# Two-layer trunk: differential attention, spatial gating, convolutional gated feed-forward, final norm

A Trainium2 kernel in Tile, and a series of changes to it. Each change is traced through the code, then its result is given.

The activations stay transposed in eight `hT` tiles, and each weight block and operand is split into a rounded high part and a low remainder, so that most products become three matmuls accumulated in PSUM. `block` loads weights two blocks ahead, and `next_block` hands them out in `specs` order. In the mixer half of a layer, generators yield matmul steps that `run` interleaves with a loop over 16 attention units, while `due` holds the work that reads each finished bank. There `Ordered` pins the calls made through it to code order on each engine; Tile adds the data dependencies and gives out the slots of each tag. The feed-forward half runs unpinned, with a three-tap convolution before the gating product.

## The inputs

The reference program's inputs, by name, type and shape:

~~~text
x: float32 [1, 512, 1024]
positions: int32 [1, 512]
attn_norm: float32 [2, 1024]
w_in: float32 [2, 1024, 2560]
sgu_v_norm: float32 [2, 512]
sgu_w_spatial: float32 [2, 4, 128, 128]
sgu_b_spatial: float32 [2, 4, 128]
lambda_q1: float32 [2, 64]
lambda_k1: float32 [2, 64]
lambda_q2: float32 [2, 64]
lambda_k2: float32 [2, 64]
subln_gain: float32 [2, 128]
w_out: float32 [2, 1024, 1024]
ffn_norm: float32 [2, 1024]
w_up: float32 [2, 1024, 5632]
conv_w: float32 [2, 3, 5632]
conv_b: float32 [2, 5632]
w_down: float32 [2, 2816, 1024]
final_norm: float32 [1024]
~~~

## The kernel

This version passes the check below.

~~~python
import math
from collections import deque
from contextlib import ExitStack
from functools import partial
import numpy as np
import concourse.bass as bass
import concourse.tile as tile
from concourse import mybir
from concourse._compat import with_exitstack
from concourse.masks import make_identity
F32 = mybir.dt.float32
F32R = mybir.dt.float32r
I32 = mybir.dt.int32
AF = mybir.ActivationFunctionType
ALU = mybir.AluOpType
PSUM = bass.MemoryType.PSUM
P = 128
S = 512
D = 1024
KD = D // P
NT = S // P
DEPTH = 2
D_SGU = 512
NG = 4
NH = 4
HD = 64
ROT = 16
HALF = ROT // 2
D_FF = 2816
NF = D_FF // P
EPS = 1e-6
THETA = 500000.0
FF_SPLIT = (12, 10)
HEAD_LATE = 6
MIX_AT = (9, 10, 12, 13)
NEG = -1e30
C_AN = 0
C_FN = C_AN + DEPTH * KD
C_LN = C_FN + DEPTH * KD
C_CW = C_LN + KD
C_CB = C_CW + DEPTH * 2 * NF * 3
C_SL = C_CB + DEPTH * 2 * NF
C_VN = C_SL + DEPTH
N_PAR = C_VN + DEPTH * NG
def _pieces():
    out, rest = [], 2.0 * math.pi
    for _ in range(4):
        e = math.floor(math.log2(rest))
        q = 2.0 ** (e - 11)
        c = math.floor(rest / q) * q
        out.append(c)
        rest -= c
    return out
TWO_PI = _pieces()
MAGIC = 1.5 * 2.0**23
@with_exitstack
def trunk(ctx: ExitStack, tc, a, out):
    nc = tc.nc
    pool = lambda name, bufs, **kw: ctx.enter_context(tc.tile_pool(name=name, bufs=bufs, **kw))
    cp = pool("cp", 1)
    wp = pool("wp", 3)
    sp = pool("sp", 43)
    ap_ = pool("ap", 2)
    tp = pool("tp", 12)
    sm = pool("sm", 6)
    lp = pool("lp", 1)
    ps_mm = pool("ps_mm", 4, space=PSUM)
    ps_sc = pool("ps_sc", 2, space=PSUM)
    ps_tr = pool("ps_tr", 2, space=PSUM)
    def slot(name):
        return sp.tile([P, S], F32R, tag="s", name=name)
    def fslot(name):
        return sp.tile([P, S], F32, tag="s", name=name)
    def tmp(name, n=S):
        return tp.tile([P, 514], F32, tag="t", name=name)[:, :n]
    def mm_bank(name):
        return ps_mm.tile([P, S], F32, tag="mm", name=name)
    def tr_bank(name):
        return ps_tr.tile([P, S], F32, tag="tr", name=name)
    pinned = [False]
    last = {}
    order = mybir.DependencyInfo(mybir.DependencyClass.NoSync, mybir.DependencyReason.DATA)
    def pin(i):
        if pinned[0]:
            i = i.ins
            if i.engine in last:
                tc.add_manual_dep(i, last[i.engine], order, reason="order")
            last[i.engine] = i.name
    class Ordered:
        def __init__(self, engine):
            self.engine = engine
        def __getattr__(self, op):
            return lambda *args, **kw: pin(getattr(self.engine, op)(*args, **kw))
    pe, act, dve, gps = Ordered(nc.tensor), Ordered(nc.scalar), Ordered(nc.vector), Ordered(nc.gpsimd)
    mm, transpose = pe.matmul, pe.transpose
    hT = [cp.tile([P, S], F32, tag=f"hT{m}", name=f"hT{m}") for m in range(KD)]
    par = cp.tile([P, N_PAR], F32, name="par")
    nc.scalar.dma_start(out=par[:, :C_CW], in_=a["par"][:, :C_CW])
    warm = cp.tile([P, 1], F32, name="warm")
    dve.memset(warm, 0.0)
    act.activation(warm, warm, AF.Sin)
    specs = []
    for l in range(DEPTH):
        specs += [a["w_in"][l, c] for c in range(20)]
        specs += [a["w_out"][l, c] for c in range(8)]
        for half in range(2):
            lo = 0 if half == 0 else FF_SPLIT[0] // 2
            hi = lo + FF_SPLIT[half] // 2
            specs += [a["w_up"][l, c] for c in range(4 * lo, 4 * hi)]
            for c in range(4):
                w = a["w_dn%d" % half][l, c]
                specs += [w[:, k * 256 : min(k + 4, FF_SPLIT[half]) * 256] for k in range(0, FF_SPLIT[half], 4)]
    loaded = []
    AHEAD = 2
    def block(i):
        while len(loaded) <= min(i + AHEAD, len(specs) - 1):
            j = len(loaded)
            n = specs[j].shape[-1]
            raw = wp.tile([P, 1024], F32, tag="raw", name=f"raw{j}", bufs=2)[:, :n]
            h = wp.tile([P, 1024], F32R, tag="wh", name=f"wh{j}")[:, :n]
            lo = wp.tile([P, 1024], F32R, tag="wl", name=f"wl{j}")[:, :n]
            if j < KD // 4:
                for k in range(4):
                    m = 4 * j + k
                    c = slice(k * 256, (k + 1) * 256)
                    nc.sync.dma_start(out=hT[m], in_=a["xT"][m])
                    nc.sync.dma_start(out=raw[:, c], in_=specs[j][:, c])
                    norm.scaled(m)
                    act.copy(h[:, c], raw[:, c])
                    dve.tensor_sub(lo[:, c], raw[:, c], h.bitcast(F32)[:, c])
                    norm.squared(m, m < 4)
            else:
                nc.sync.dma_start(out=raw, in_=specs[j])
                act.copy(h, raw)
                mixer = j % (len(specs) // DEPTH) < 28
                eng = gps if mixer and j > 4 or j % 3 == 1 else dve
                eng.tensor_sub(lo, raw, h.bitcast(F32))
            loaded.append((h, lo))
        return loaded[i]
    nxt = [0]
    def next_block():
        nxt[0] += 1
        return block(nxt[0] - 1)
    def feat_step(banks, x, w, col, first, last):
        (xh, xl), (h, lo) = x, w
        for j, b in enumerate(banks):
            c = slice(col + j * P, col + j * P + P)
            mm(b, h[:, c], xh, start=first, stop=False)
            mm(b, h[:, c], xl, start=False, stop=False)
            mm(b, lo[:, c], xh, start=False, stop=last)
    def feat_gemm(banks, xs):
        for k, x in enumerate(xs):
            if k % 4 == 0:
                w = next_block()
            feat_step(banks, x, w, k % 4 * 256, k == 0, k == len(xs) - 1)
            yield
    def tok_gemm(banks, xs):
        for k, (xh, xl) in enumerate(xs):
            if k % 4 == 0:
                h, lo = next_block()
            c = slice(k % 4 * 256, (k % 4 + 1) * 256)
            last = k == len(xs) - 1
            for t in range(NT):
                ts = slice(t * P, (t + 1) * P)
                o = banks[t // 2][:, t % 2 * 256 : t % 2 * 256 + 256]
                mm(o, xh[:, ts], h[:, c], start=k == 0 and t % 2 == 0, stop=False)
                mm(o, xh[:, ts], lo[:, c], start=False, stop=False)
                mm(o, xl[:, ts], h[:, c], start=False, stop=last and t % 2 == 1)
            yield
    def run(steps, n=None):
        for i, _ in enumerate(steps):
            if due:
                due.popleft()()
            if i + 1 == n:
                break
    due = deque()
    def nothing():
        pass
    def flush():
        while due:
            due.popleft()()
    ident = cp.tile([P, P], F32, name="ident")
    make_identity(nc, ident)
    mask = cp.tile([P, S], F32, name="mask")
    gps.memset(mask, 0.0)
    gps.affine_select(
        out=mask[:, S - P :], in_=mask[:, S - P :], compare_op=ALU.is_ge, fill=NEG,
        base=0, pattern=[[-1, P]], channel_multiplier=1,
    )
    CT = cp.tile([P, S], F32, name="CT")
    ST = cp.tile([P, S], F32, name="ST")
    wides = []
    def rotary_tables():
        W = NT * HALF
        posf = sm.tile([P, NT], F32, tag="posf", name="posf", bufs=1)
        v = nc.vector
        v.tensor_copy(posf, posi)
        T = lambda n: sm.tile([P, W], F32, tag=n, name=n, bufs=1)
        r = T("rr")
        v.tensor_tensor(
            out=r.rearrange("p (t f) -> p t f", f=HALF),
            in0=posf.unsqueeze(2).to_broadcast([P, NT, HALF]),
            in1=invf.unsqueeze(1).to_broadcast([P, NT, HALF]),
            op=ALU.mult,
        )
        def turns(name, unit):
            k = T(name)
            v.tensor_scalar(k, r, 1.0 / (2.0 * math.pi) / unit, MAGIC, op0=ALU.mult, op1=ALU.add)
            v.tensor_scalar(k, k, MAGIC, unit, op0=ALU.subtract, op1=ALU.mult)
            return k
        def less(k, c):
            v.scalar_tensor_tensor(r, k, -TWO_PI[c], r, op0=ALU.mult, op1=ALU.add)
        k1 = turns("k1", 2.0**24)
        less(k1, 0)
        less(k1, 1)
        k2 = turns("k2", 2.0**12)
        less(k2, 0)
        less(k1, 2)
        less(k2, 1)
        k3 = turns("k3", 1.0)
        less(k3, 0)
        less(k3, 1)
        less(k2, 2)
        less(k3, 2)
        less(k1, 3)
        less(k2, 3)
        v.tensor_scalar(r, r, math.pi, -math.pi, op0=ALU.min, op1=ALU.max)
        cs = T("cs")
        v.tensor_scalar(cs, r, -1.0, None, op0=ALU.mult)
        v.tensor_tensor(out=cs, in0=cs, in1=r, op=ALU.max)
        v.tensor_scalar(cs, cs, -1.0, math.pi / 2, op0=ALU.mult, op1=ALU.add)
        sn = T("sn")
        nc.scalar.activation(sn, r, AF.Sin)
        nc.scalar.activation(cs, cs, AF.Sin)
        for nm, src, dst, fill in (("c", cs, CT, 1.0), ("s", sn, ST, 0.0)):
            wide = tp.tile([P, 514], F32, tag="t", name=f"wide{nm}")[:, :S]
            nc.gpsimd.memset(wide, fill)
            w5 = wide.rearrange("p (t c x f) -> p t c x f", t=NT, c=2, f=HALF)
            s3 = src.rearrange("p (t f) -> p t f", f=HALF)
            for c in range(2):
                if nm == "c":
                    v.tensor_copy(w5[:, :, c, 0, :], s3)
                else:
                    v.tensor_scalar(w5[:, :, c, 0, :], s3, -1.0, None, op0=ALU.mult)
                v.tensor_copy(w5[:, :, c, 1, :], s3)
            wides.append((nm, wide, dst))
    def rotary_turn():
        for nm, wide, dst in wides:
            bank = tr_bank(f"rot{nm}")
            for t in range(NT):
                transpose(bank[:, t * P : (t + 1) * P], wide[:, t * P : (t + 1) * P], ident)
            dve.tensor_copy(dst, bank)
    SHUF = [(i + HALF if i < HALF else i - HALF if i < ROT else i) for i in range(32)]
    def rsqrt(x, n, name):
        y = sm.tile([P, n], F32, tag=f"rs{n}", name=name, bufs=4)
        t = sm.tile([P, n], F32, tag=f"rt{n}", name=f"{name}t", bufs=2)
        v = nc.vector
        v.tensor_scalar(y.bitcast(I32), x.bitcast(I32), -0.5, 1597463007.0, op0=ALU.mult, op1=ALU.add)
        v.tensor_scalar(x, x, -0.5, None, op0=ALU.mult)
        for _ in range(3):
            v.tensor_mul(t, x, y)
            v.tensor_mul(t, t, y)
            v.scalar_tensor_tensor(y, t, 1.5, y, op0=ALU.add, op1=ALU.mult)
        return y
    class Norm:
        def __init__(self, tag, gcol, keep=False):
            self.tag, self.gcol, self.keep = tag, gcol, keep
            self.acc = lp.tile([P, S], F32, tag="acc", name=f"acc_{tag}", bufs=1)
            self.parts = []
        def feed(self, m):
            self.scaled(m)
            self.squared(m)
        def scaled(self, m):
            g = par[:, self.gcol + m : self.gcol + m + 1]
            if self.keep:
                hg = fslot(f"hg{m}_{self.tag}")
                act.activation(hg, hT[m], AF.Identity, scale=g)
                self.parts.append(hg)
            else:
                h = slot(f"gh{m}_{self.tag}")
                lo = slot(f"gl{m}_{self.tag}")
                act.activation(h, hT[m], AF.Identity, scale=g)
                dve.scalar_tensor_tensor(lo, hT[m], g, h.bitcast(F32), op0=ALU.mult, op1=ALU.subtract)
                self.parts.append((h, lo))
        def squared(self, m, on_pool=False):
            sq = self.acc if m == 0 else tmp(f"sq{m}_{self.tag}")
            if on_pool:
                gps.tensor_mul(sq, hT[m], hT[m])
            else:
                act.activation(sq, hT[m], AF.Square)
            if m > 0:
                (dve if m == KD - 1 else gps).tensor_add(self.acc, self.acc, sq)
        def sums(self):
            bank = tr_bank(f"ss_{self.tag}")
            for t in range(NT):
                transpose(bank[:, t * P : (t + 1) * P], self.acc[:, t * P : (t + 1) * P], ident)
            ss = sm.tile([P, NT], F32, tag="ss", name=f"ss_{self.tag}", bufs=2)
            dve.reduce_sum(ss, bank.rearrange("p (t d) -> p t d", t=NT), axis=mybir.AxisListType.X)
            nc.vector.tensor_scalar(ss, ss, 1.0 / D, EPS, op0=ALU.mult, op1=ALU.add)
            self.rcol = rsqrt(ss, NT, f"rcol_{self.tag}")
        def rows(self):
            rb = tr_bank(f"sr_{self.tag}")
            for t in range(NT):
                transpose(
                    rb[:, t * P : (t + 1) * P], self.rcol[:, t : t + 1].to_broadcast([P, P]), ident
                )
            self.rstd = lp.tile([P, S], F32, tag="rstd", name=f"rstd_{self.tag}")
            nc.scalar.copy(self.rstd, rb)
    def split(name, src, eng=None):
        h, lo = slot(f"{name}h"), slot(f"{name}l")
        act.copy(h, src)
        (eng or dve).tensor_sub(lo, src, h.bitcast(F32))
        return h, lo
    posi = sm.tile([P, NT], I32, tag="posi", name="posi", bufs=1)
    nc.scalar.dma_start(out=posi, in_=a["pos"])
    invf = sm.tile([P, HALF], F32, tag="invf", name="invf", bufs=1)
    nc.scalar.dma_start(out=invf, in_=a["invf"].partition_broadcast(P))
    norm = Norm("a0", C_AN)
    block(0)
    rotary_tables()
    nc.sync.dma_start(out=par[:, C_CW:], in_=a["par"][:, C_CW:])
    for l in range(DEPTH):
        lam_init = 0.8 - 0.6 * float(np.exp(-0.3 * l))
        xs = norm.parts
        lamv = tmp(f"lamv{l}", 4 * HD).rearrange("p (v d) -> p v d", d=HD)
        nc.sync.dma_start(out=lamv, in_=a["lam"][l].rearrange("(v d) -> v d", d=HD).partition_broadcast(P))
        bsb = lp.tile([P, NG, P], F32, tag="bsb", name=f"bsb{l}")
        nc.sync.dma_start(out=bsb, in_=a["b_s"][l].partition_broadcast(P))
        wsp = tmp(f"wsp{l}").rearrange("p (g q) -> p g q", g=NG)
        nc.sync.dma_start(out=wsp, in_=a["w_sT"][l])
        def small():
            lpr = sm.tile([P, 2, HD], F32, tag="lpr", name=f"lpr{l}", bufs=1)
            dve.tensor_mul(lpr, lamv[:, 0::2, :], lamv[:, 1::2, :])
            lsum = sm.tile([P, 2], F32, tag="lsum", name=f"lsum{l}", bufs=1)
            dve.reduce_sum(lsum, lpr, axis=mybir.AxisListType.X)
            act.activation(lsum, lsum, AF.Exp)
            nlam = sm.tile([P, 1], F32, tag="nlam", name=f"nlam{l}", bufs=2)
            dve.tensor_sub(nlam, lsum[:, 1:2], lsum[:, 0:1])
            dve.tensor_scalar(nlam, nlam, -lam_init, None, op0=ALU.add)
            sgain = sm.tile([P, 1], F32, tag="sgain", name=f"sgain{l}", bufs=2)
            dve.tensor_scalar(sgain, par[:, C_SL + l : C_SL + l + 1], 1.0 - lam_init, None, op0=ALU.mult)
            return nlam, sgain
        ws_h = lp.tile([P, NG, P], F32R, tag="wsh", name=f"wsh{l}")
        ws_l = lp.tile([P, NG, P], F32R, tag="wsl", name=f"wsl{l}")
        def spatial():
            gps.affine_select(
                out=wsp, in_=wsp, compare_op=ALU.is_ge, fill=0.0, base=0,
                pattern=[[0, NG], [1, P]], channel_multiplier=-1,
            )
            act.copy(ws_h, wsp)
            gps.tensor_sub(ws_l, wsp, ws_h.bitcast(F32))
        qs, ks = [None] * NH, [None] * NH
        va = [lp.tile([P, NH, 2, P], F32R, tag=f"va{t}", name=f"va{t}_{l}") for t in range(NT)]
        scale = HD**-0.5
        def rope(banks, store, at, name):
            t1, sh = [None, None], [None, None]
            def turn(j):
                sh[j] = tmp(f"{name}{l}_{at + j}sh")
                dve.stream_shuffle(sh[j], banks[j], SHUF)
                t1[j] = tmp(f"{name}{l}_{at + j}t1")
                dve.tensor_mul(t1[j], banks[j], Cr)
                gps.tensor_mul(sh[j], sh[j], Sr)
                gps.tensor_add(t1[j], t1[j], sh[j])
            def part(j):
                store[at + j] = split(f"{name}{l}_{at + j}", t1[j])
            due.extend([partial(turn, 0), partial(turn, 1), partial(part, 0), partial(part, 1)])
        def queries(hp):
            banks = [mm_bank(f"q{2 * hp + j}_{l}") for j in range(2)]
            yield from feat_gemm(banks, xs)
            rope(banks, qs, 2 * hp, "q")
        def keys(hp):
            banks = [mm_bank(f"k{2 * hp + j}_{l}") for j in range(2)]
            yield from feat_gemm(banks, xs)
            rope(banks, ks, 2 * hp, "k")
        def values(hp):
            banks = [mm_bank(f"va{b}_{hp}_{l}") for b in range(2)]
            yield from tok_gemm(banks, xs)
            def view(t):
                src = banks[t // 2][:, t % 2 * 256 : t % 2 * 256 + 256].rearrange("p (h d) -> p h d", h=2)
                return src, va[t][:, 2 * hp : 2 * hp + 2], norm.rcol[:, t : t + 1]
            def high(t):
                src, dst, r = view(t)
                act.activation(dst[:, :, 0], src, AF.Identity, scale=r)
            def low(t):
                src, dst, r = view(t)
                dve.scalar_tensor_tensor(
                    dst[:, :, 1], src, r, dst.bitcast(F32)[:, :, 0], op0=ALU.mult, op1=ALU.subtract
                )
            due.extend([
                lambda: (high(0), high(1)), lambda: (low(0), low(1), high(2), high(3)), lambda: (low(2), low(3)),
            ])
        vg, us, ya, ys = [None] * 2, [None] * NG, [None] * NH, [None] * NG
        def gate_values(gp):
            banks = [mm_bank(f"vs{b}_{gp}_{l}") for b in range(2)]
            yield from tok_gemm(banks, xs)
            gs = sm.tile([P, 8], F32, tag="gs", name=f"gs{l}_{gp}", bufs=2)
            vts, sqs = [None] * 2, [None] * 2
            r = []
            def gelu(b):
                vts[b] = tmp(f"vs{l}_{gp}_{b}")
                for x in range(2):
                    c = slice(x * 256, x * 256 + 256)
                    t = 2 * b + x
                    act.activation(vts[b][:, c], banks[b][:, c], AF.Gelu_apprx_tanh, scale=norm.rcol[:, t : t + 1])
            def square(b):
                sqs[b] = tmp(f"vq{l}_{gp}_{b}")
                act.activation(sqs[b], vts[b], AF.Square)
            def sums():
                for b in range(2):
                    dve.reduce_sum(
                        gs[:, 4 * b : 4 * b + 4], sqs[b].rearrange("p (x d) -> p x d", d=P), axis=mybir.AxisListType.X
                    )
                nc.vector.tensor_scalar(gs, gs, 1.0 / P, EPS, op0=ALU.mult, op1=ALU.add)
                r.append(rsqrt(gs, 8, f"gr{l}_{gp}"))
            def normed(b):
                v3 = vts[b].rearrange("p (x d) -> p x d", d=P)
                rb = r[0][:, 4 * b : 4 * b + 4].unsqueeze(2).to_broadcast([P, 4, P])
                dve.tensor_tensor(out=v3, in0=v3, in1=rb, op=ALU.mult)
            def parts():
                vg[gp] = [split(f"vg{l}_{gp}_{b}", vts[b]) for b in range(2)]
            due.extend([
                partial(gelu, 0), partial(gelu, 1), lambda: (square(0), square(1)), sums, nothing, nothing,
                lambda: (normed(0), normed(1)), parts,
            ])
        def gates(c):
            banks = [mm_bank(f"u{2 * c + j}_{l}") for j in range(2)]
            yield from feat_gemm(banks, xs)
            def one(j):
                us[2 * c + j] = fslot(f"u{2 * c + j}_{l}")
                dve.tensor_mul(us[2 * c + j], banks[j], norm.rstd)
            due.extend([partial(one, 0), partial(one, 1)])
        def gelu(g):
            act.activation(us[g], us[g], AF.Gelu_apprx_tanh)
        def mix(g):
            bm = mm_bank(f"mx{l}_{g}")
            for t in range(NT):
                osl = bm[:, t * P : (t + 1) * P]
                vh, vl = vg[g // 2][t // 2]
                o = (t % 2 * 2 + g % 2) * P
                vsl = slice(o, o + P)
                mm(osl, vh[:, vsl], ws_h[:, g, :], start=True, stop=False)
                mm(osl, vh[:, vsl], ws_l[:, g, :], start=False, stop=False)
                mm(osl, vl[:, vsl], ws_h[:, g, :], start=False, stop=True)
            def biased():
                ys[g] = fslot(f"y{l}_{g}")
                dve.scalar_tensor_tensor(
                    ys[g].rearrange("p (c q) -> p c q", c=NT),
                    bm.rearrange("p (c q) -> p c q", c=NT),
                    par[:, C_VN + l * NG + g : C_VN + l * NG + g + 1],
                    bsb[:, g, :].unsqueeze(1).to_broadcast([P, NT, P]),
                    op0=ALU.mult, op1=ALU.add,
                )
            return biased
        def gated(g):
            dve.tensor_mul(ys[g], ys[g], us[g])
            ys[g] = split(f"ys{l}_{g}", ys[g])
        class Head:
            def __init__(self, h):
                self.o = tmp(f"o{l}_{h}")
                self.esum = sm.tile([P, 2, NT], F32, tag="esum", name=f"esum{l}_{h}")
                self.ssq = sm.tile([P, NT], F32, tag="ssq", name=f"ssq{l}_{h}")
        class Unit:
            def __init__(self, h, qt, head):
                self.h, self.qt, self.n, self.head = h, qt, (qt + 1) * P, head
                self.name = f"{l}_{h}_{qt}"
            def scores(self):
                (qh, ql), (kh, kl) = qs[self.h], ks[self.h]
                n = self.n
                qsl = slice(n - P, n)
                bk = [ps_sc.tile([P, S], F32, tag="sc", name=f"sc{self.name}_{c}") for c in range(2)]
                for x, y, st, en in ((qh, kh, True, False), (qh, kl, False, False), (ql, kh, False, True)):
                    for c in range(2):
                        rows = slice(c * HD, (c + 1) * HD)
                        mm(bk[c][:, :n], x[rows, qsl], y[rows, :n], start=st, stop=en)
                self.mn = sm.tile([P, 2], F32, tag="mn", name=f"mn{self.name}")
                self.p = [tmp(f"s{self.name}_{c}") for c in range(2)]
                for c in range(2):
                    dve.tensor_tensor_reduce(
                        out=self.p[c][:, :n], in0=bk[c][:, :n], in1=mask[:, S - n :], op0=ALU.add, op1=ALU.min,
                        scale=-scale, scalar=3e38, accum_out=self.mn[:, c : c + 1],
                    )
            def exps(self):
                n, qt = self.n, self.qt
                for c in range(2):
                    p = self.p[c][:, :n]
                    act.activation(
                        p, p, AF.Exp, bias=self.mn[:, c : c + 1], scale=-1.0,
                        accum_out=self.head.esum[:, c, qt : qt + 1],
                    )
            def difference(self):
                n, qt = self.n, self.qt
                e0, e1 = [self.head.esum[:, c, qt : qt + 1] for c in range(2)]
                p0, p1 = [self.p[c][:, :n] for c in range(2)]
                cf = sm.tile([P, 2], F32, tag="cf", name=f"cf{self.name}")
                nc.vector.reciprocal(cf[:, 0:1], e1)
                nc.vector.scalar_tensor_tensor(cf[:, 1:2], e0, cf[:, 0:1], nlam, op0=ALU.mult, op1=ALU.mult)
                dve.scalar_tensor_tensor(p0, p1, cf[:, 1:2], p0, op0=ALU.mult, op1=ALU.add)
            def turn(self):
                self.bt = tr_bank(f"at{self.name}")
                for kt in range(self.qt + 1):
                    ksl = slice(kt * P, (kt + 1) * P)
                    transpose(self.bt[:, ksl], self.p[0][:, ksl], ident)
            def high(self):
                n = self.n
                self.a = [ap_.tile([P, S], F32R, tag=f"aT{x}", name=f"aT{x}{self.name}") for x in "hl"]
                act.copy(self.a[0][:, :n], self.bt[:, :n])
            def low(self):
                n = self.n
                ah, al = self.a
                dve.tensor_sub(al[:, :n], self.bt[:, :n], ah.bitcast(F32)[:, :n])
            def values(self):
                ah, al = self.a
                qt = self.qt
                self.bo = tr_bank(f"av{self.name}")
                for kt in range(qt + 1):
                    ksl = slice(kt * P, (kt + 1) * P)
                    v = va[kt][:, self.h]
                    mm(self.bo[:, : 2 * P], ah[:, ksl], v.rearrange("p x d -> p (x d)"), start=kt == 0, stop=False)
                    mm(self.bo[:, :P], al[:, ksl], v[:, 0], start=False, stop=kt == qt)
                self.o = self.head.o[:, qt * P : (qt + 1) * P]
            def out(self):
                dve.reduce_sum(self.o, self.bo[:, : 2 * P].rearrange("p (x d) -> p d x", x=2), axis=mybir.AxisListType.X)
            def out_square(self):
                sq = sm.tile([P, P], F32, tag="osq", name=f"osq{self.name}", bufs=2)
                act.activation(sq, self.o, AF.Square, accum_out=self.head.ssq[:, self.qt : self.qt + 1])
            def out_rms(self):
                v, ssq = nc.vector, self.head.ssq
                r0 = sm.tile([P, NT], F32, tag="r0", name=f"r0{self.name}")
                v.reciprocal(r0, self.head.esum[:, 0])
                v.tensor_mul(ssq, ssq, r0)
                v.tensor_mul(ssq, ssq, r0)
                v.tensor_scalar(ssq, ssq, 1.0 / P, EPS, op0=ALU.mult, op1=ALU.add)
                self.r = rsqrt(ssq, NT, f"or{self.name}")
                v.tensor_mul(self.r, self.r, r0)
            def out_norm(self):
                o3 = self.head.o.rearrange("p (t d) -> p t d", t=NT)
                dve.tensor_tensor(out=o3, in0=o3, in1=self.r.unsqueeze(2).to_broadcast([P, NT, P]), op=ALU.mult)
            def out_turn(self):
                self.bt = (mm_bank if self.h < 2 else tr_bank)(f"ot{self.name}")
                for t in range(NT):
                    transpose(self.bt[:, t * P : (t + 1) * P], self.head.o[:, t * P : (t + 1) * P], ident)
            def out_high(self):
                yh, yl = ya[self.h] = slot(f"yah{self.name}"), slot(f"yal{self.name}")
                act.activation(yh, self.bt, AF.Identity, scale=sgain)
            def out_low(self):
                yh, yl = ya[self.h]
                dve.scalar_tensor_tensor(yl, self.bt, sgain, yh.bitcast(F32), op0=ALU.mult, op1=ALU.subtract)
        def products():
            yield from gate_values(0)
            yield from queries(0)
            yield from gate_values(1)
            yield from keys(0)
            yield from values(0)
            yield from queries(1)
            yield from keys(1)
            yield from values(1)
            yield from gates(0)
            yield from gates(1)
            yield from project()
        pairs = []
        def project():
            pairs.extend([mm_bank(f"wo{2 * c + j}_{l}") for j in range(2)] for c in range(2))
            for k0 in range(0, KD, 2):
                w = next_block()
                for c in range(2):
                    for k in (k0, k0 + 1):
                        x = [ya[0], ya[1], ya[2], ys[0], ys[1], ys[2], ys[3], ya[3]][k]
                        feat_step(pairs[c], x, w, (2 * c + k - k0) * 256, k == 0, k == KD - 1)
                        yield
        pinned[0] = True
        last.clear()
        steps = products()
        run(steps, 8)
        due.extend([nothing, nothing])
        run(steps, 2)
        norm.sums()
        run(steps, 3)
        norm.rows()
        run(steps, 2)
        if l == 0:
            rotary_turn()
        Cr, Sr = fslot(f"Cr{l}"), fslot(f"Sr{l}")
        dve.tensor_mul(Cr, CT, norm.rstd)
        dve.tensor_mul(Sr, ST, norm.rstd)
        run(steps, 13)
        spatial()
        run(steps, 12)
        nlam, sgain = small()
        todo = [(h, qt) for h in range(NH) for qt in range(NT)]
        units = []
        biased = []
        def at(i):
            return units[i] if 0 <= i < len(units) else None
        for i in range(len(todo) + 2):
            u0 = None
            u1, u2, u3 = at(i - 1), at(i - 2), at(i - 3)
            ot = at(i - HEAD_LATE)
            if ot and ot.qt < NT - 1:
                ot = None
            if ot:
                ot.out_turn()
                ot.out_high()
            if u3:
                u3.out()
            if biased:
                biased.pop()()
            if i < len(todo):
                h, qt = todo[i]
                if qt == 0:
                    head = Head(h)
                units.append(Unit(h, qt, head))
                u0 = units[i]
                u0.scores()
            if ot:
                ot.out_low()
            run(steps, 1)
            if u1:
                u1.turn()
            if u0:
                u0.exps()
            elif i == len(todo):
                gelu(0)
                gelu(1)
            if u3:
                u3.out_square()
                if u3.qt == NT - 1:
                    u3.out_rms()
            run(steps, 1)
            if u1:
                u1.high()
            if u0:
                u0.difference()
            if u1:
                u1.low()
            n3 = at(i - 4)
            if n3 and n3.qt == NT - 1:
                n3.out_norm()
            if u2:
                u2.values()
            if i in MIX_AT:
                biased.append(mix(MIX_AT.index(i)))
            if i < 8:
                run(steps, 1)
            if i == len(todo):
                gated(0)
                gelu(2)
                gelu(3)
        end = units[-1]
        end.out()
        run(steps, 1)
        gated(1)
        end.out_square()
        end.out_rms()
        run(steps, 2)
        gated(2)
        run(steps, 2)
        end.out_norm()
        gated(3)
        run(steps, 1)
        end.out_turn()
        end.out_high()
        end.out_low()
        run(steps)
        flush()
        mixed = [ya[0], ya[1], ya[2], ys[0], ys[1], ys[2], ys[3], ya[3]]
        norm = Norm(f"f{l}", C_FN + l * KD)
        def residual(c, banks):
            for j in range(2):
                m = 2 * c + j
                dve.tensor_add(hT[m], banks[j], hT[m])
                norm.feed(m)
        for c in range(2):
            residual(c, pairs[c])
        for c in range(2, 4):
            banks = [mm_bank(f"wo{2 * c + j}_{l}") for j in range(2)]
            run(feat_gemm(banks, mixed))
            residual(c, banks)
        pinned[0] = False
        xs = norm.parts
        def conv(bank, f, name):
            u = tmp(f"up_{name}", S + 2)
            gps.memset(u[:, 0:2], 0.0)
            dve.tensor_mul(u[:, 2:], bank, norm.rstd)
            w = lambda j: par[:, C_CW + (l * 2 * NF + f) * 3 + j :][:, 0:1]
            b = par[:, C_CB + l * 2 * NF + f :][:, 0:1]
            c = tmp(name)
            act.activation(c, u[:, 0:S], AF.Identity, scale=w(0), bias=b)
            for j in (1, 2):
                dve.scalar_tensor_tensor(c, u[:, j : j + S], w(j), c, op0=ALU.mult, op1=ALU.add)
            return c
        f0 = 0
        last_layer = l == DEPTH - 1
        for half in range(2):
            nf = FF_SPLIT[half]
            acts = []
            for pr in range(nf // 2):
                f = f0 + 2 * pr
                gb = [mm_bank(f"g{f + j}_{l}") for j in range(2)]
                steps = feat_gemm(gb, xs)
                vb = [mm_bank(f"v{f + j}_{l}") for j in range(2)]
                more = feat_gemm(vb, xs)
                if half == 0 and pr == 0:
                    run(steps, 6)
                    norm.sums()
                    run(steps)
                    run(more, 1)
                    norm.rows()
                run(steps)
                gs = []
                for j in range(2):
                    c = conv(gb[j], f + j, f"cg{l}_{f + j}")
                    act.activation(c, c, AF.Silu)
                    gs.append(c)
                run(more)
                for j in range(2):
                    c = conv(vb[j], NF + f + j, f"cv{l}_{f + j}")
                    dve.tensor_mul(c, c, gs[j])
                    acts.append(split(f"ac{l}_{f + j}", c, gps))
            f0 += nf
            if half == 1:
                norm = Norm(f"a{l + 1}", C_LN if last_layer else C_AN + (l + 1) * KD, keep=last_layer)
            for c in range(4):
                banks = [mm_bank(f"dn{half}_{2 * c + j}_{l}") for j in range(2)]
                run(feat_gemm(banks, acts))
                for j in range(2):
                    m = 2 * c + j
                    dve.tensor_add(hT[m], banks[j], hT[m])
                    if half == 1:
                        norm.feed(m)
    norm.sums()
    norm.rows()
    for m in range(KD):
        y = norm.parts[m]
        (gps if m % 3 == 2 else nc.vector).tensor_mul(y, y, norm.rstd)
        nc.sync.dma_start(out=out[m], in_=y)
def _block(w, c0, n, k0, nk):
    b = w[k0 * P : (k0 + nk) * P, c0 : c0 + n].reshape(nk, P, n)
    return b.transpose(1, 0, 2).reshape(P, nk * n)
def _feat(w, c0):
    return [_block(w, c0, 256, k, 4) for k in range(0, KD, 4)]
def _cols(v):
    return v.reshape(v.shape[0] // P, P, *v.shape[1:]).swapaxes(0, 1)
def _layout(i):
    w_in, w_up, w_dn, w_out = i["w_in"], i["w_up"], i["w_down"], i["w_out"]
    o_v, o_q, o_k, o_a = 512, 1024, 1536, 2048
    win, wup, wd0, wd1, wout = [], [], [], [], []
    n0, n1 = FF_SPLIT
    for l in range(DEPTH):
        w = w_in[l]
        win.append([b for c in (o_v, o_q, o_v + 256, o_k, o_a, o_q + 256, o_k + 256, o_a + 256, 0, 256) for b in _feat(w, c)])
        wo = w_out[l].reshape(KD, P, D)[[4, 5, 6, 0, 1, 2, 3, 7]].reshape(D, D)
        part = lambda c, k, n: _block(wo, 256 * c, 256, k, n)
        both = lambda k: np.concatenate([part(0, k, 2), part(1, k, 2)], axis=1)
        wout.append([both(k) for k in (0, 2, 4, 6)] + [b for c in (2, 3) for b in _feat(wo, 256 * c)])
        wup.append([b for c in range(NF // 2) for o in (0, D_FF) for b in _feat(w_up[l], o + 256 * c)])
        wd0.append([_block(w_dn[l], 256 * c, 256, 0, n0) for c in range(4)])
        wd1.append([_block(w_dn[l], 256 * c, 256, n0, n1) for c in range(4)])
    par = np.concatenate(
        [_cols(i["attn_norm"][l]) for l in range(DEPTH)]
        + [_cols(i["ffn_norm"][l]) for l in range(DEPTH)]
        + [_cols(i["final_norm"])]
        + [_cols(np.ascontiguousarray(i["conv_w"][l].T)).reshape(P, -1) for l in range(DEPTH)]
        + [_cols(i["conv_b"][l]) for l in range(DEPTH)]
        + [i["subln_gain"].T]
        + [_cols(i["sgu_v_norm"][l]) for l in range(DEPTH)],
        axis=1,
    )
    lam = np.stack([i["lambda_q1"], i["lambda_k1"], i["lambda_q2"], i["lambda_k2"]], axis=1)
    invf = (THETA ** (-np.arange(0, ROT, 2, dtype=np.float64) / ROT)).astype(np.float32)
    return {
        "xT": i["x"][0].T.reshape(KD, P, S),
        "pos": i["positions"][0].reshape(NT, P).T,
        "invf": invf,
        "par": par,
        "lam": lam.reshape(DEPTH, 4 * HD),
        "b_s": i["sgu_b_spatial"].reshape(DEPTH, NG * P),
        "w_sT": i["sgu_w_spatial"].transpose(0, 3, 1, 2),
        "w_in": np.array(win), "w_out": np.array(wout), "w_up": np.array(wup),
        "w_dn0": np.array(wd0), "w_dn1": np.array(wd1),
    }
def kernel(**inputs):
    import concourse.bacc as _bacc
    from concourse.bass_utils import run_bass_kernel_spmd as _run
    nc = _bacc.Bacc("TRN2", target_bir_lowering=False, num_devices=1)
    arrays, aps = {}, {}
    for name, v in _layout({k: np.asarray(v) for k, v in inputs.items()}).items():
        v = np.ascontiguousarray(v)
        arrays[f"in_{name}"] = v
        aps[name] = nc.dram_tensor(f"in_{name}", v.shape, mybir.dt.from_np(v.dtype), kind="ExternalInput").ap()
    out = nc.dram_tensor("out_0", (KD, P, S), F32, kind="ExternalOutput").ap()
    with tile.TileContext(nc) as tc:
        trunk(tc, aps, out)
    r = _run(nc, [arrays], core_ids=[0])
    got = np.asarray(r.results[0]["out_0"])
    return np.ascontiguousarray(got.reshape(D, S).T).reshape(1, S, D)
~~~

## The check

Each version is built for the chip and then run in the instruction-level simulator with its race detector on. The run must end, and the outputs must be finite and agree with the reference within bounds. A version can fail by a data race (a PSUM bank conflict among them), a semaphore race, a deadlock, NaN or inf, wrong values, a read of memory that it has not written, or a refusal by the build. The simulator fills memory that was never written with NaN and refuses most reads of bytes that still belong to an earlier tile. Tile gives a tile its slot at its first write; tiles of one tag take their slots in the order in which the code first writes them, while other ready work may be reordered; a deadlock over slots is found when the kernel is built.

## Change 1, to the kernel above

~~~diff
--- before.py
+++ after.py
@@ -32,7 +32,7 @@
 THETA = 500000.0
 FF_SPLIT = (12, 10)
 HEAD_LATE = 6
-MIX_AT = (9, 10, 12, 13)
+MIX_AT = (8, 9, 13, 14)
 NEG = -1e30
 C_AN = 0
 C_FN = C_AN + DEPTH * KD
@@ -697,13 +697,10 @@
                 f = f0 + 2 * pr
                 gb = [mm_bank(f"g{f + j}_{l}") for j in range(2)]
                 steps = feat_gemm(gb, xs)
-                vb = [mm_bank(f"v{f + j}_{l}") for j in range(2)]
-                more = feat_gemm(vb, xs)
                 if half == 0 and pr == 0:
                     run(steps, 6)
                     norm.sums()
                     run(steps)
-                    run(more, 1)
                     norm.rows()
                 run(steps)
                 gs = []
@@ -711,7 +708,8 @@
                     c = conv(gb[j], f + j, f"cg{l}_{f + j}")
                     act.activation(c, c, AF.Silu)
                     gs.append(c)
-                run(more)
+                vb = [mm_bank(f"v{f + j}_{l}") for j in range(2)]
+                run(feat_gemm(vb, xs))
                 for j in range(2):
                     c = conv(vb[j], NF + f + j, f"cv{l}_{f + j}")
                     dve.tensor_mul(c, c, gs[j])
~~~

The change sets `MIX_AT` to (8, 9, 13, 14) and creates `vb` and runs its whole product only after the gate convolutions. Two things are to be checked: whether `next_block` still hands gate and value products their blocks in `specs` order, and whether each `mix` bank, and each `out_turn` bank of heads 0 and 1, finds one of four `ps_mm` slots without waiting on work ordered behind its own first write.

`_layout` builds `wup` per pair of tiles with `for o in (0, D_FF) for b in _feat(...)`: two gate blocks, then two value blocks. `run(steps)` draws the gate pair's two blocks, and `run(feat_gemm(vb, xs))` draws the next two before the following pair begins. `next_block` follows `specs`.

The mixer part runs 40 steps before the unit loop and 24 in trips 0 to 7. Trip 8 runs steps 65 and 66, which open the two `gates(0)` banks and finish reading only the first `values(1)` bank. `mix(0)` now ends trip 8 and takes that freed slot, so four of four `ps_mm` slots are held.

`ot.out_turn()` at the top of trip 9 needs a fifth. The second `values(1)` bank is read by `low(2), low(3)` at step 67, pinned behind `ot.out_low()`. The gate banks are read at steps 73 and 74, after matmuls pinned behind `out_turn`. The mix bank is read by `biased`, whose `ys[g]` of tag "s" must be first written after `yh` of the same tag, and `out_high` writes `yh` from the bank of `out_turn`. No slot can come free, so the schedule is stuck.

Verdict: it deadlocks.

Result: the version deadlocked.

~~~text
DeadlockException: Deadlock detected!
Tile bsb1_4995 (needed by I-4996, InstDMACopy from kernel.py::328) is waiting for a slot of tag 'bsb' of pool 'lp' (bufs=1); all of that tag's slots are held by bsb0_260.
Tile raw21_1873 (needed by I-1876, InstDMACopy from kernel.py::133) is waiting for a slot of tag 'raw' of pool 'wp' (bufs=2); all of that tag's slots are held by raw19_1618, raw20_1740.
Tile ot0_0_3_1527 (needed by I-1528, InstMatmult from kernel.py::93) is waiting for a slot of tag 'mm' of pool 'ps_mm' (bufs=4); all of that tag's slots are held by mx0_0_1514, u0_0_1464, u1_0_1465, va1_1_0_1214.
If the tiles on a line above must be live at the same time, raise bufs= for their tag or give some of them another tag.
  line 789, in kernel: with tile.TileContext(nc) as tc:
~~~

## Change 2, to the kernel above

~~~diff
--- before.py
+++ after.py
@@ -31,8 +31,8 @@
 EPS = 1e-6
 THETA = 500000.0
 FF_SPLIT = (12, 10)
-HEAD_LATE = 6
-MIX_AT = (9, 10, 12, 13)
+HEAD_LATE = 5
+MIX_AT = (9, 11, 13, 15)
 NEG = -1e30
 C_AN = 0
 C_FN = C_AN + DEPTH * KD
@@ -133,7 +133,7 @@
                 nc.sync.dma_start(out=raw, in_=specs[j])
                 act.copy(h, raw)
                 mixer = j % (len(specs) // DEPTH) < 28
-                eng = gps if mixer and j > 4 or j % 3 == 1 else dve
+                eng = gps if mixer or j % 3 == 1 else dve
                 eng.tensor_sub(lo, raw, h.bitcast(F32))
             loaded.append((h, lo))
         return loaded[i]
@@ -193,7 +193,7 @@
     def rotary_tables():
         W = NT * HALF
         posf = sm.tile([P, NT], F32, tag="posf", name="posf", bufs=1)
-        v = nc.vector
+        v = dve
         v.tensor_copy(posf, posi)
         T = lambda n: sm.tile([P, W], F32, tag=n, name=n, bufs=1)
         r = T("rr")
@@ -230,11 +230,11 @@
         v.tensor_tensor(out=cs, in0=cs, in1=r, op=ALU.max)
         v.tensor_scalar(cs, cs, -1.0, math.pi / 2, op0=ALU.mult, op1=ALU.add)
         sn = T("sn")
-        nc.scalar.activation(sn, r, AF.Sin)
-        nc.scalar.activation(cs, cs, AF.Sin)
+        act.activation(sn, r, AF.Sin)
+        act.activation(cs, cs, AF.Sin)
         for nm, src, dst, fill in (("c", cs, CT, 1.0), ("s", sn, ST, 0.0)):
             wide = tp.tile([P, 514], F32, tag="t", name=f"wide{nm}")[:, :S]
-            nc.gpsimd.memset(wide, fill)
+            gps.memset(wide, fill)
             w5 = wide.rearrange("p (t c x f) -> p t c x f", t=NT, c=2, f=HALF)
             s3 = src.rearrange("p (t f) -> p t f", f=HALF)
             for c in range(2):
@@ -305,7 +305,7 @@
                     rb[:, t * P : (t + 1) * P], self.rcol[:, t : t + 1].to_broadcast([P, P]), ident
                 )
             self.rstd = lp.tile([P, S], F32, tag="rstd", name=f"rstd_{self.tag}")
-            nc.scalar.copy(self.rstd, rb)
+            act.copy(self.rstd, rb)
     def split(name, src, eng=None):
         h, lo = slot(f"{name}h"), slot(f"{name}l")
         act.copy(h, src)
@@ -536,15 +536,14 @@
                 o3 = self.head.o.rearrange("p (t d) -> p t d", t=NT)
                 dve.tensor_tensor(out=o3, in0=o3, in1=self.r.unsqueeze(2).to_broadcast([P, NT, P]), op=ALU.mult)
             def out_turn(self):
-                self.bt = (mm_bank if self.h < 2 else tr_bank)(f"ot{self.name}")
+                self.bt = tr_bank(f"ot{self.name}")
                 for t in range(NT):
                     transpose(self.bt[:, t * P : (t + 1) * P], self.head.o[:, t * P : (t + 1) * P], ident)
-            def out_high(self):
-                yh, yl = ya[self.h] = slot(f"yah{self.name}"), slot(f"yal{self.name}")
+            def out_parts(self):
+                yh, yl = slot(f"yah{self.name}"), slot(f"yal{self.name}")
                 act.activation(yh, self.bt, AF.Identity, scale=sgain)
-            def out_low(self):
-                yh, yl = ya[self.h]
                 dve.scalar_tensor_tensor(yl, self.bt, sgain, yh.bitcast(F32), op0=ALU.mult, op1=ALU.subtract)
+                ya[self.h] = yh, yl
         def products():
             yield from gate_values(0)
             yield from queries(0)
@@ -574,15 +573,16 @@
         due.extend([nothing, nothing])
         run(steps, 2)
         norm.sums()
+        if l == 0:
+            rotary_tables()
         run(steps, 3)
         norm.rows()
-        run(steps, 2)
         if l == 0:
             rotary_turn()
         Cr, Sr = fslot(f"Cr{l}"), fslot(f"Sr{l}")
         dve.tensor_mul(Cr, CT, norm.rstd)
         dve.tensor_mul(Sr, ST, norm.rstd)
-        run(steps, 13)
+        run(steps, 15)
         spatial()
         run(steps, 12)
         nlam, sgain = small()
@@ -594,12 +594,6 @@
         for i in range(len(todo) + 2):
             u0 = None
             u1, u2, u3 = at(i - 1), at(i - 2), at(i - 3)
-            ot = at(i - HEAD_LATE)
-            if ot and ot.qt < NT - 1:
-                ot = None
-            if ot:
-                ot.out_turn()
-                ot.out_high()
             if u3:
                 u3.out()
             if biased:
@@ -611,9 +605,12 @@
                 units.append(Unit(h, qt, head))
                 u0 = units[i]
                 u0.scores()
+            ot = at(i - HEAD_LATE)
+            if ot and ot.qt < NT - 1:
+                ot = None
+            run(steps, 1)
             if ot:
-                ot.out_low()
-            run(steps, 1)
+                ot.out_turn()
             if u1:
                 u1.turn()
             if u0:
@@ -632,6 +629,8 @@
                 u0.difference()
             if u1:
                 u1.low()
+            if ot:
+                ot.out_parts()
             n3 = at(i - 4)
             if n3 and n3.qt == NT - 1:
                 n3.out_norm()
@@ -658,8 +657,7 @@
         gated(3)
         run(steps, 1)
         end.out_turn()
-        end.out_high()
-        end.out_low()
+        end.out_parts()
         run(steps)
         flush()
         mixed = [ya[0], ya[1], ya[2], ys[0], ys[1], ys[2], ys[3], ya[3]]
@@ -696,22 +694,17 @@
             for pr in range(nf // 2):
                 f = f0 + 2 * pr
                 gb = [mm_bank(f"g{f + j}_{l}") for j in range(2)]
-                steps = feat_gemm(gb, xs)
-                vb = [mm_bank(f"v{f + j}_{l}") for j in range(2)]
-                more = feat_gemm(vb, xs)
+                run(feat_gemm(gb, xs))
                 if half == 0 and pr == 0:
-                    run(steps, 6)
                     norm.sums()
-                    run(steps)
-                    run(more, 1)
                     norm.rows()
-                run(steps)
                 gs = []
                 for j in range(2):
                     c = conv(gb[j], f + j, f"cg{l}_{f + j}")
                     act.activation(c, c, AF.Silu)
                     gs.append(c)
-                run(more)
+                vb = [mm_bank(f"v{f + j}_{l}") for j in range(2)]
+                run(feat_gemm(vb, xs))
                 for j in range(2):
                     c = conv(vb[j], NF + f + j, f"cv{l}_{f + j}")
                     dve.tensor_mul(c, c, gs[j])
~~~

The change pins the rotary work, calls `rotary_tables` again after `norm.sums`, moves every `out_turn` to `tr_bank`, merges its readers into `out_parts`, and reschedules heads, mixes and up-projections. Two things are to be checked: whether `CT` and `ST` come out right and the "t" slots suffice with `wides` filled by both calls, and whether two `ps_tr` slots serve `out_turn`, `turn` and `values` without a circular wait.

Each call of `rotary_tables` appends two entries to `wides`, so `rotary_turn` copies c, s, c, s into `CT`, `ST`, `CT`, `ST`. Both calls compute from the same `posi` and `invf`, and the single-buffered "sm" tiles of the first have all their readers coded before the second. The second copies store the same numbers, ahead of `Cr` and `Sr`. Until then tag "t" holds four `wide` tiles, `lamv`, `wsp`, two `vts` and two `sqs`: ten of 12 slots.

A trip opens with `u3.out()`, which frees the `bo` of the trip before; that trip's `bt` banks were read by `high`, `low` and `out_parts` coded in it. Both `ps_tr` slots are free when `ot.out_turn()` (trips 8, 12, 16) takes one and `u1.turn()` the other. `u1.high()`, `u1.low()` and `ot.out_parts()` read both banks before `u2.values()` writes a third.

Each mix bank in `ps_mm` joins only two gate banks and is read at the top of the next trip. Every slot waited for is released by code further up, so the pinned order closes no circle.

Verdict: it passes the check.

Result: the version passed the check.

## Change 3, on top of change 2

~~~diff
--- before.py
+++ after.py
@@ -305,7 +305,7 @@
                     rb[:, t * P : (t + 1) * P], self.rcol[:, t : t + 1].to_broadcast([P, P]), ident
                 )
             self.rstd = lp.tile([P, S], F32, tag="rstd", name=f"rstd_{self.tag}")
-            act.copy(self.rstd, rb)
+            nc.scalar.copy(self.rstd, rb)
     def split(name, src, eng=None):
         h, lo = slot(f"{name}h"), slot(f"{name}l")
         act.copy(h, src)
@@ -432,7 +432,7 @@
         def gelu(g):
             act.activation(us[g], us[g], AF.Gelu_apprx_tanh)
         def mix(g):
-            bm = mm_bank(f"mx{l}_{g}")
+            bm = tr_bank(f"mx{l}_{g}")
             for t in range(NT):
                 osl = bm[:, t * P : (t + 1) * P]
                 vh, vl = vg[g // 2][t // 2]
@@ -518,8 +518,10 @@
                     mm(self.bo[:, : 2 * P], ah[:, ksl], v.rearrange("p x d -> p (x d)"), start=kt == 0, stop=False)
                     mm(self.bo[:, :P], al[:, ksl], v[:, 0], start=False, stop=kt == qt)
                 self.o = self.head.o[:, qt * P : (qt + 1) * P]
-            def out(self):
-                dve.reduce_sum(self.o, self.bo[:, : 2 * P].rearrange("p (x d) -> p d x", x=2), axis=mybir.AxisListType.X)
+            def out_high(self):
+                act.copy(self.o, self.bo[:, :P])
+            def out_low(self):
+                dve.tensor_add(self.o, self.bo[:, P : 2 * P], self.o)
             def out_square(self):
                 sq = sm.tile([P, P], F32, tag="osq", name=f"osq{self.name}", bufs=2)
                 act.activation(sq, self.o, AF.Square, accum_out=self.head.ssq[:, self.qt : self.qt + 1])
@@ -592,12 +594,7 @@
         def at(i):
             return units[i] if 0 <= i < len(units) else None
         for i in range(len(todo) + 2):
-            u0 = None
-            u1, u2, u3 = at(i - 1), at(i - 2), at(i - 3)
-            if u3:
-                u3.out()
-            if biased:
-                biased.pop()()
+            u0 = u1 = u2 = u3 = None
             if i < len(todo):
                 h, qt = todo[i]
                 if qt == 0:
@@ -605,14 +602,19 @@
                 units.append(Unit(h, qt, head))
                 u0 = units[i]
                 u0.scores()
+            u1, u2, u3 = at(i - 1), at(i - 2), at(i - 3)
             ot = at(i - HEAD_LATE)
             if ot and ot.qt < NT - 1:
                 ot = None
+            if u3:
+                u3.out_high()
             run(steps, 1)
             if ot:
                 ot.out_turn()
             if u1:
                 u1.turn()
+            if u3:
+                u3.out_low()
             if u0:
                 u0.exps()
             elif i == len(todo):
@@ -634,6 +636,8 @@
             n3 = at(i - 4)
             if n3 and n3.qt == NT - 1:
                 n3.out_norm()
+            if biased:
+                biased.pop()()
             if u2:
                 u2.values()
             if i in MIX_AT:
@@ -645,8 +649,9 @@
                 gelu(2)
                 gelu(3)
         end = units[-1]
-        end.out()
+        end.out_high()
         run(steps, 1)
+        end.out_low()
         gated(1)
         end.out_square()
         end.out_rms()
~~~

The change unpins the `rstd` copy, gives `mix` a `tr_bank`, splits `out` into `out_high` and `out_low`, and moves `biased` to just before `values`. Two things are to be checked: whether `head.o` holds the full sum before `out_square` reads it, and whether `out_turn` and `turn` get `ps_tr` slots while `bo` and a `mix` bank are held, without waiting on work behind them.

`out_high` copies `self.bo[:, :P]` into `self.o` on the scalar engine, and `out_low` adds `self.bo[:, P : 2 * P]` to it with one PSUM input. `out_square` is coded after both, in the loop and for `end`, so the data dependency gives it the full sum.

Trip 11 ends with `values` of unit 9 and `mix(1)` holding both `ps_tr` slots. In trip 12 the `out_low` of unit 9 can run, since nothing ahead of it on the vector engine needs `out_turn`. Its `bo` slot goes to `ot.out_turn()` for head 1. The slots now hold the mix bank and the `out_turn` bank, and `u1.turn()` for unit 11 needs a third.

The mix bank is released by `biased`, now coded after `u1.low()` on the pinned vector order, and `u1.low()` reads the bank `turn` has yet to write. The `out_turn` bank is released by `out_parts`, whose scalar read is pinned behind `u1.high()` and whose vector read is behind `u1.low()`. Both releases wait for `turn`, and `turn` waits for either release. The schedule cannot advance.

Verdict: it deadlocks.

Result: the version deadlocked.

~~~text
DeadlockException: Deadlock detected!
Tile bsb1_5067 (needed by I-5068, InstDMACopy from kernel.py::328) is waiting for a slot of tag 'bsb' of pool 'lp' (bufs=1); all of that tag's slots are held by bsb0_260.
Tile raw23_2150 (needed by I-2153, InstDMACopy from kernel.py::133) is waiting for a slot of tag 'raw' of pool 'wp' (bufs=2); all of that tag's slots are held by raw21_1938, raw22_2063.
Tile at0_2_3_1822 (needed by I-1823, InstMatmult from kernel.py::93) is waiting for a slot of tag 'tr' of pool 'ps_tr' (bufs=2); all of that tag's slots are held by mx0_1_1771, ot0_1_3_1817.
If the tiles on a line above must be live at the same time, raise bufs= for their tag or give some of them another tag.
  line 789, in kernel: with tile.TileContext(nc) as tc:
~~~

## Change 4, to the kernel above

~~~diff
--- before.py
+++ after.py
@@ -125,15 +125,19 @@
                     c = slice(k * 256, (k + 1) * 256)
                     nc.sync.dma_start(out=hT[m], in_=a["xT"][m])
                     nc.sync.dma_start(out=raw[:, c], in_=specs[j][:, c])
+                    if m < 2:
+                        dve.tensor_copy(h[:, c], raw[:, c])
                     norm.scaled(m)
-                    act.copy(h[:, c], raw[:, c])
+                    if m >= 2:
+                        act.copy(h[:, c], raw[:, c])
                     dve.tensor_sub(lo[:, c], raw[:, c], h.bitcast(F32)[:, c])
-                    norm.squared(m, m < 4)
+                    if m < 4:
+                        norm.squared(m, True)
             else:
                 nc.sync.dma_start(out=raw, in_=specs[j])
                 act.copy(h, raw)
                 mixer = j % (len(specs) // DEPTH) < 28
-                eng = gps if mixer and j > 4 or j % 3 == 1 else dve
+                eng = gps if mixer and j > 1 or j % 3 == 1 else dve
                 eng.tensor_sub(lo, raw, h.bitcast(F32))
             loaded.append((h, lo))
         return loaded[i]
~~~

The change copies the first two weight slices on the vector engine, limits `norm.squared` in `block` to m below 4, and moves more `lo` subtractions to gpsimd. Two things are to be checked: whether each slice of `h` is written before the `lo` subtraction reads it, and whether `acc` holds the squares of all eight `hT` tiles when `norm.sums` reads it.

For m = 0 and 1 `dve.tensor_copy(h[:, c], raw[:, c])` stands ahead of `norm.scaled(m)`; for m from 2 to 7 `act.copy(h[:, c], raw[:, c])` stands after it. In each pass `dve.tensor_sub(lo[:, c], ...)` follows, so all eight slices of `h` have one writer, coded before the subtraction that reads them. The later blocks 2 and 3 only change the engine of their subtraction. The weight parts are right.

`norm.squared` is the only place that squares `hT` into `acc`. For the norm with tag "a0" it is called from `block` alone, since `feed` is used only for the norms made later. The line is now under `if m < 4:`, so m = 0 writes `acc`, m = 1, 2 and 3 add to it, and no line adds tiles 4 to 7.

`sums` reduces `acc` over 512 features and still multiplies by `1.0 / D` with D = 1024. Half the squares are missing from the mean, and `rcol` and `rstd` come out too large. Everything that layer 0 scales by them, including `Cr`, `Sr` and the gates, carries wrong values into the output.

Verdict: it gives wrong values.

Result: the version gave wrong values.

~~~text
output 0 (1, 512, 1024): relative error 5.300e-01 (under 2e-2 is asked for); farthest at (0, 264, 678): -0.32838478684425354 for 7.3874711990356445
~~~
